# A change to a kernel

A Trainium2 kernel in raw Bass. Each change is traced through the code before it is run; then its result is given, and at the end why.

## The inputs

From the reference program:

~~~python
D_MODEL = 1024
BATCH = 1
SEQ = 128
DEPTH = 2
DEC_BATCH = 1
DEC_SEQ = 256
PAST_LEN = 128
GRID_W = 64
CHUNK = 128
Q_BLOCK = 128
SGU_GROUPS = 4
SGU_WIDTH = 256
MLA_HEADS = 4
MLA_Q_LORA = 256
MLA_KV_LORA = 128
MLA_NOPE = 64
MLA_ROPE = 32
MLA_V = 64
NA_HEADS = 4
NA_HEAD_DIM = 64
NA_WIN_ROWS = 8
NA_WIN_COLS = 16
DIFF_HEADS = 4
DIFF_QK_DIM = 64
DIFF_V_DIM = 2 * DIFF_QK_DIM
N_BRANCHES = 4
PEER_HEADS = 8
PEER_N_KEYS = 128
PEER_N_EXPERTS = PEER_N_KEYS * PEER_N_KEYS
PEER_KEY_DIM = 256
PEER_TOPK = 16
PEER_TOKEN_BLOCK = 128
ROPE_THETA = 10000.0
LN_EPS = 1e-6
NEG_BIG = -1e30
DEEPNORM_ALPHA = (2 * DEPTH) ** 0.25
DEEPNORM_BETA = (8 * DEPTH) ** -0.25
SPLITS = (SGU_WIDTH, SGU_WIDTH,
          MLA_Q_LORA, MLA_KV_LORA, MLA_ROPE,
          NA_HEADS * NA_HEAD_DIM, NA_HEADS * NA_HEAD_DIM, NA_HEADS * NA_HEAD_DIM,
          DIFF_HEADS * 2 * DIFF_QK_DIM, DIFF_HEADS * 2 * DIFF_QK_DIM, DIFF_HEADS * DIFF_V_DIM)
IN_WIDTH = sum(SPLITS)
~~~

The reference program's inputs, by name, type and shape:

~~~text
x_prompt: float32 [1, 128, 1024]
x_sample: float32 [1, 256, 1024]
cache_mla_ckv: float32 [1, 2, 128, 128]
cache_mla_krope: float32 [1, 2, 128, 32]
cache_na_k: float32 [1, 2, 128, 4, 64]
cache_na_v: float32 [1, 2, 128, 4, 64]
cache_diff_k: float32 [1, 2, 128, 4, 128]
cache_diff_v: float32 [1, 2, 128, 4, 128]
c: float32 [1, 1024]
c_ctx: float32 [1024]
w_mod: float32 [2, 1024, 6144]
b_mod: float32 [2, 6144]
w_in: float32 [2, 1024, 3232]
sgu_norm_g: float32 [2, 256]
sgu_w: float32 [2, 4, 128, 128]
sgu_b: float32 [2, 4, 128]
mla_q_norm_g: float32 [2, 256]
mla_w_uq: float32 [2, 256, 384]
mla_kv_norm_g: float32 [2, 128]
mla_w_ukv: float32 [2, 128, 512]
na_rpb: float32 [2, 4, 15, 31]
diff_lambda_q1: float32 [2, 64]
diff_lambda_k1: float32 [2, 64]
diff_lambda_q2: float32 [2, 64]
diff_lambda_k2: float32 [2, 64]
diff_norm_g: float32 [2, 128]
w_branch_a: float32 [2, 256, 1024]
w_branch_b: float32 [2, 256, 1024]
w_branch_c: float32 [2, 256, 1024]
w_branch_d: float32 [2, 512, 1024]
w_gate: float32 [2, 1024, 4096]
b_gate: float32 [2, 4096]
w_out: float32 [2, 1024, 1024]
ln1_g: float32 [2, 1024]
ln1_b: float32 [2, 1024]
peer_w_q: float32 [2, 1024, 2048]
peer_subkeys: float32 [2, 8, 2, 128, 128]
peer_u: float32 [2, 16384, 1024]
peer_v: float32 [2, 16384, 1024]
ln2_g: float32 [2, 1024]
ln2_b: float32 [2, 1024]
~~~

## The kernel

This version passes the check below. Parts that the changes do not touch are left out, as marked.

~~~python
from contextlib import ExitStack
import math
import numpy as np
import concourse.bass as bass
from concourse import mybir
F32 = mybir.dt.float32
I32 = mybir.dt.int32
U32 = mybir.dt.uint32
ALU = mybir.AluOpType
ACT = mybir.ActivationFunctionType
AX = mybir.AxisListType
P = 128
D = 1024
KD = D // P
DEPTH = 2
NT = 3
GRID_W = 64
EPS = 1e-6
ALPHA = (2 * DEPTH) ** 0.25
HEADS = 4
NOPE, ROPE, MV = 64, 32, 64
MQK = NOPE + ROPE
NA_D = 64
DQK, DV = 64, 128
PH, TOPK, NKEYS = 8, 16, 128
NEXP = NKEYS * NKEYS
KSEL = PH * TOPK
NEG_BIG = -1e30
LOWEST = -3.0e38
IN_W = 3232
AU, AV, CQ, CKV, KR, NQ, NK, NV, DQ, DK, DVO = 0, 256, 512, 768, 896, 928, 1184, 1440, 1696, 2208, 2720
C_CKV, C_KR, C_NK, C_NV, C_DK, C_DV, C_W = 0, 128, 160, 416, 672, 1184, 1696
OUT_A, OUT_B, OUT_C, OUT_D = 0, 256, 512, 768
# ... lines 34 to 36 left out
W_SLOT = 1024
W_RING = 6
TT_FIRST = [0, 3, 7, 11]
B_NQ, B_NK, B_DQ, B_DK, TT_BLOCKS = 3, 5, 7, 11, 15
TT_SRC = [[CQ, CQ + 128, CKV], [NQ, NQ + 128, NK, NK + 128],
          [DQ + 128 * i for i in range(4)], [DK + 128 * i for i in range(4)]]
TT_CACHE = {0: [(2, C_CKV)], 1: [(2, C_NK), (3, C_NK + 128)], 3: [(i, C_DK + 128 * i) for i in range(4)]}
BRANCH_K = [2, 2, 2, 4]
HEAD_LAG = 2
P_BUFS = 6
SMALL_UQ, SMALL_KV = 0, 1
S_UKV, S_SW = 0, 512
STAGES = [(0, (0,)), (0, (1, 2)), (1, (0,)), (1, (1, 2))]
LATENT, CONTEXT = (1, 3), (0, 2)
EXPERT_TILES = [(0, 0), (0, 1), (0, 2), (1, 0), (1, 1), (1, 2)]
TILE_NO = {lt: n for n, lt in enumerate(EXPERT_TILES)}
TILES = len(EXPERT_TILES)
ALL_EXPERTS = KSEL * TILES
SMALL = 8
TIGHT, TOGETHER = (0, 3), (4, 5)
PAIR = 2
STEP_EXPERTS = [tuple(range(e, e + PAIR)) for e in range(0, ALL_EXPERTS, PAIR)]
ALL_STEPS = len(STEP_EXPERTS)
STEP_OF = {e: g for g, es in enumerate(STEP_EXPERTS) for e in es}
FIRST_STEP = [STEP_OF[KSEL * n] for n in range(TILES)] + [ALL_STEPS]
def done_at(apart, packed):
    out = []
    for g, es in enumerate(STEP_EXPERTS):
        n = es[0] // KSEL
        at = g + (packed if n in TOGETHER else apart)
        out.append(max(at, out[-1] + (g == FIRST_STEP[n])) if out else at)
    return out
GELU_AT, WTS_AT, DIAG_AT, SUM_AT = done_at(1, 1), done_at(2, 1), done_at(3, 2), done_at(4, 2)
PLACES = SUM_AT[-1] + 1
def steps_at(when):
    out = [[] for _ in range(PLACES)]
    for p, g in enumerate(when):
        out[g].append(p)
    return out
GELU_IN, WTS_IN, DIAG_IN, SUM_IN = steps_at(GELU_AT), steps_at(WTS_AT), steps_at(DIAG_AT), steps_at(SUM_AT)
V_LAG = 6
U_SMALL, V_SMALL, U_MORE, V_MORE = 4, 7, 5, 5
RINGS = U_SMALL + V_SMALL
MORE = 5
PACKED = RINGS // 2 + MORE
CELLS = RINGS + 2 * MORE
MORE_AT = 13184
def row_slots():
    slot, use, before, uses, last = {}, {}, {}, {}, {}
    for n in range(TILES):
        for k in range(KSEL):
            e = KSEL * n + k
            if n not in TOGETHER:
                more = n not in TIGHT
                cu, cv = k % (U_SMALL + U_MORE * more), k % (V_SMALL + V_MORE * more)
                cu = cu if cu < U_SMALL else RINGS + cu - U_SMALL
                cv = U_SMALL + cv if cv < V_SMALL else RINGS + U_MORE + cv - V_SMALL
                takes = [("u", e, cu, (cu,)), ("v", e, cv, (cv,))]
            else:
                c = 2 * ((k + RINGS // 2) % PACKED)
                takes = [("uv", e, CELLS + c // 2, (c, c + 1) if c < RINGS - 1 else (c + 1, c + 2))]
# ... lines 98 to 105 left out
ROW_SLOT, ROW_USE, ROW_BEFORE = row_slots()
def rows_of_dot(e):
    return ("uv" if e // KSEL in TOGETHER else "u", e)
def rows_of_sum(e):
    return ("uv" if e // KSEL in TOGETHER else "v", e)
M_BANKS = 6
HEAD_GROUPS = 4
HG = PH // HEAD_GROUPS
TOPK_PIECES = 15
BEST_PIECE = 11
def spread(ap, axis, n):
    shape = list(ap.shape)
    shape[axis] = n
    return ap.broadcast_to(shape)
def heads_of(m):
    return [(i, kind, h) for kind in "BCD" for i in range(len(STAGES[m][1])) for h in range(HEADS)]
def head_step(m, w):
    heads = heads_of(m)
    scores = [("s", m, w, n) for n in range(2 if heads[w][1] == "D" else 1)] if w < len(heads) else []
    pt = [("pt", m, w - HEAD_LAG)] if 0 <= w - HEAD_LAG < len(heads) else []
    o = [("o", m, w - HEAD_LAG - 1)] if w > HEAD_LAG else []
    return scores, pt + o
def branch_items(m, b):
    ot = [("ot", m, b, k) for k in range(BRANCH_K[b])]
    out = []
    for half in range(2):
        gates = [("gate", m, b, 4 * half + n) for n in range(4)]
        products = [("br", m, b, 4 * half + n) for n in range(4)]
        if half == 0:
            out += {0: ot, 3: gates + ot}.get(b, ot + gates) + products
        else:
            out += gates + products
    if b == 3:
        out[len(out) // 2:len(out) // 2] = [("ln1_rows", m)] + [("gb", m, q) for q in range(2)]
    return out
def gates_first(m):
    return [("gate", m, 0, n) for n in range(4)]
def middle_order(m):
    heads = heads_of(m)
    per = len(heads) // 3
    for w in range(len(heads) + HEAD_LAG + 1):
        p = min(w // per, 2)
        i = w - p * per
        scores, rest = head_step(m, w)
        if i == 0:
# ... lines 151 to 154 left out
            for n, x in enumerate(late):
                share[wait + n * (steps - wait) // len(late)].append(x)
        yield from scores
        yield from share[i]
        yield from rest
def mod_stage(l):
    return CONTEXT[l]
def modt(l, j):
    return ("modt", mod_stage(l), j, l)
def mod_by_vector(l, j):
    return l == 0 and j >= 4
def mod_items(l, parts):
    out, parts = [], list(parts)
    for n, j in enumerate(parts):
        if mod_by_vector(l, j):
            out += [("macc", mod_stage(l), j, k, l) for k in range(2)] + [modt(l, j)]
        else:
            out += [("mod", mod_stage(l), j, l)] + ([modt(l, parts[n - 1])] if n else [])
    return out if mod_by_vector(l, parts[-1]) else out + [modt(l, parts[-1])]
def stage_items(m):
    l, tiles = STAGES[m]
    T = len(tiles)
# ... lines 177 to 209 left out
    def proj(j):
        return [("proj", 1, j, i) for i in range(len(latent))]
# ... lines 212 to 226 left out
WORK = work()
PLACE = {x: n for n, x in enumerate(WORK)}
def cost(x):
    T = len(STAGES[x[1]][1])
    return {"mod": 7, "modt": 1, "macc": 6, "hT": 1, "proj": 7, "norms": 12 * T, "gate": 1.8 * T, "sgu": 1, "tt": 1,
            "mq": 2, "kv": 1, "mqt": 1, "mkt": 1, "s": 1.5, "pt": 1, "o": 1, "ot": 1, "br": 0.6 * T, "outs": 8, "gb": 1.5,
            "mix": 7, "ln1": 9, "h2T": 2, "h2": 1, "pq": 1.8 * T, "ps": 1, "topk": 12 / HEAD_GROUPS}.get(x[0], 0)
def deal(first, last, steps):
    total = sum(cost(x) for x in WORK[first:last])
    out, done, n = [], 0.0, first
    for i in range(len(steps)):
        while n < last and done < total * (i + 1) / len(steps):
            done += cost(WORK[n])
            n += 1
        out.append(n)
    return out
# ... lines 243 to 255 left out
        first, last = PLACE[("topk", m + 1, 0, 1, 2)], begin[min(m + 3, 4)]
# ... lines 257 to 263 left out
def finish_items(n):
    return [("fsum", n)] + [("fg", n, q) for q in range(2)] + [("fin", n)] + [("fl", n, q) for q in range(4)]
FINISH_AT = {SUM_AT[FIRST_STEP[n + 1] - 1]: n for n in range(TILES)}
def program():
    at, g, out = schedule(), 0, []
    for place in range(len(WORK) + 1):
        while g < len(at) and at[g] <= place:
            out.append(("step", g))
            if g in FINISH_AT:
                out += finish_items(FINISH_AT[g])
            g += 1
        out += WORK[place:place + 1]
    return out
PROGRAM = program()
LATENT_SHARE = {"proj": (1, 1), "mix": (1, 1), "pq": (1, 1), "gate": (1, 1), "br": (1, 1), "ps": (1, 1), "h2": (1, 1),
                "s": (2, 3), "pt": (2, 3), "o": (2, 3), "ot": (2, 3), "tt": (2, 3), "kv": (2, 3), "mqt": (2, 3), "mkt": (2, 3)}
def vector_sums():
    at, out = schedule(), []
    for e in range(ALL_EXPERTS):
        k, place = e % KSEL, at[SUM_AT[STEP_OF[e]]]
        x = WORK[place] if place < len(WORK) else ("end", -1)
        n, of = LATENT_SHARE.get(x[0], (0, 1)) if x[1] in LATENT else (0, 1) if x[0] in ("topk", "norms", "ln1") else (1, 4)
        out.append(SMALL <= k and (k + 1) * n // of > k * n // of)
    return out
VECTOR_SUM = vector_sums()
def by_vector(e):
    return VECTOR_SUM[e]
SUM_NO, _sums = [], {True: 0, False: 0}
for _e in range(ALL_EXPERTS):
    SUM_NO.append(_sums[by_vector(_e)])
    _sums[by_vector(_e)] += 1
def sums_before(e, vector):
    return sum(by_vector(i) == vector for i in range(e))
XN_NO, _made = {}, 0
# ... lines 298 to 305 left out
EXPERT_WORK = ("step", "fsum", "fg", "fin", "fl")
FIXED_BY = {"proj": "a", "gate": "a", "sgu": "v", "mq": "v", "kv": "a", "mqt": "v", "mkt": "a", "pt": "a", "ot": "a",
# ... lines 308 to 322 left out
NO_PSUM = ("begin", "macc", "norms", "outs", "ln1_rows", "ln1", "topk", "step", "fsum", "fin")
ITEMS = [x for x in PROGRAM if x[0] not in NO_PSUM]
INDEX = {x: n for n, x in enumerate(ITEMS)}
EVAC_BY = [evacuator(x) for x in ITEMS]
EVAC_COUNT = []
# ... lines 328 to 331 left out
ROWS = [x[1:] for x in WORK if x[0] == "s"]
ROW_NO = {x: n for n, x in enumerate(ROWS)}
LOCAL = {x: n - ROW_NO[(x[0], 0, 0)] for n, x in enumerate(ROWS)}
D_HEADS = [x for x in ROWS if heads_of(x[0])[x[1]][1] == "D" and x[2] == 0]
C_HEADS = [x for x in ROWS if heads_of(x[0])[x[1]][1] == "C" and x[0] in LATENT]
SLOTS = []
# ... lines 338 to 357 left out
SLOT_OF = {s: n for n, s in enumerate(SLOTS)}
HEAD_SLOTS = W_RING + RINGS * D // W_SLOT
HEAD_LAST = max(n for n, s in enumerate(SLOTS) if s[1] == 0)
# ... lines 361 to 391 left out
PACK = ([("mod", j, q) for j in range(12) for q in range(4)] + [("in", j, q) for j in range(7) for q in range(4)]
# ... lines 393 to 395 left out
PACK_OF = {s: n for n, s in enumerate(PACK)}
def slot_width(s):
    if s[0] == "small" and s[2] == SMALL_UQ:
        return 768
    if s[0] == "in":
        return 2 * min(512, IN_W - 512 * s[2])
    return W_SLOT
class Views:
    def __init__(self, work, words, T, base):
# ... lines 405 to 408 left out
        def take(n):
            at[0] += n
            return at[0] - n
        def region(o, n):
            assert o + n <= words
            return work[:, o:o + n]
# ... lines 415 to 462 left out
        small = cands + 2048
        assert HG * 256 <= 1024 and (base or small + 896 <= MORE_AT)
        self.S = [region(scores + 2048 * i, 2048).rearrange("p (c n) -> p c n", c=16) for i in range(T)]
        self.cand, self.eq = region(cands, 1024), region(cands + 1024, 1024)
# ... lines 467 to 472 left out
M_WORDS = 25952
HEAD_BASE = 10560
def build(nc, a, outs):
    with ExitStack() as ctx:
        def sb(name, words, dt=F32):
            return ctx.enter_context(nc.sbuf_tensor(name, [P, words], dt))
        def sem(name):
            return ctx.enter_context(nc.semaphore(name))
# ... lines 481 to 486 left out
        wring = sb("wring", W_RING * W_SLOT)
        stat = sb("stat", 256)
        pstat = sb("pstat", 32)
        work = sb("work", M_WORDS)
        i16 = sb("i16", 256, U32)[:, :].rearrange("p (c k) -> p c k", c=16)
        bi = sb("bi", 256, U32)[:, :].rearrange("p (r n) -> p r n", r=2)
        gates = sb("gates", NT * KSEL)
        experts = sb("experts", NT * KSEL, I32)
        h2a = sb("h2a", D)
        acc = sb("acc", D)
        wdiag = sb("wdiag", SMALL * P)[:, :].rearrange("p (j n) -> p j n", j=SMALL)
        dots = sb("dots", SMALL)
        acts = sb("acts", SMALL)
        wts = sb("wts", SMALL)
        ring = sb("ring", RINGS * D)
        psum = ctx.enter_context(nc.psum_tensor("psum", [P, 8, 512], F32))
        ident = consts[:, K_ID:K_ID + P]
        ones = consts[:, K_ON:K_ON + 1]
        VIEW = [Views(work, M_WORDS, len(tiles), 0 if m else HEAD_BASE) for m, (_, tiles) in enumerate(STAGES)]
        def pair_of_rows(key):
            c = 2 * (ROW_SLOT[key] - CELLS) * D
            return ring[:, c:c + 2 * D] if c + 2 * D <= RINGS * D else work[:, MORE_AT + c - 2 * (RINGS // 2) * D:MORE_AT + c - 2 * (RINGS // 2) * D + 2 * D]
        def row(what, e):
            if e // KSEL not in TOGETHER:
                c = ROW_SLOT[(what, e)] * D
                return ring[:, c:c + D] if c < RINGS * D else work[:, MORE_AT + c - RINGS * D:MORE_AT + c - RINGS * D + D]
            both = pair_of_rows(("uv", e))
            return both[:, 0:D] if what == "u" else both[:, D:2 * D]
        def weights(n, width):
            p = W_PLACE[n]
            if p < W_RING:
                return wring[:, p * W_SLOT:p * W_SLOT + width]
            return ring[:, (p - W_RING) * W_SLOT:(p - W_RING) * W_SLOT + width]
        def h2_of(t):
            return h2a[:, :] if t == 0 else VIEW[LATENT[0]].h2[:, t - 1, :]
        setup_loaded, silu_done = sem("setup_loaded"), sem("silu_done")
        psum_full, dve_evac, act_evac, probs_ready = sem("psum_full"), sem("dve_evac"), sem("act_evac"), sem("probs_ready")
        w_ready = [sem(f"w_ready{i}") for i in range(HEAD_SLOTS)]
        part_used = sem("part_used")
        rows_in, cache_in, bias_in, ln1_in = (sem(n) for n in ("rows_in", "cache_in", "bias_in", "ln1_in"))
        stored, y_stored = sem("stored"), sem("y_stored")
        dve_step = sem("dve_step")
        macc_ready, xn_ready, norms_ready, new_ready, kb_ready = (
            sem(n) for n in ("macc_ready", "xn_ready", "norms_ready", "new_ready", "kb_ready"))
        cols_ready = sem("cols_ready")
        lam_in, lam_out, sq_in, sq_out, psq_in, psq_out = (sem(n) for n in ("lam_in", "lam_out", "sq_in", "sq_out", "psq_in", "psq_out"))
        negmax_ready, weights_ready = sem("negmax_ready"), sem("weights_ready")
        outs_ready, merge_done, x_ready = sem("outs_ready"), sem("merge_done"), sem("x_ready")
        best_ready, gate_exp, experts_ready = sem("best_ready"), sem("gate_exp"), sem("experts_ready")
        got = [sem(f"got{i}") for i in range(CELLS + PACKED)]
        dots_ready, gelu_ready, wts_ready, diags_made, rows_added, rows_acc = (
            sem(n) for n in ("dots_ready", "gelu_ready", "wts_ready", "diags_made", "rows_added", "rows_acc"))
        sums_ready, sums_free = sem("sums_ready"), sem("sums_free")
        def bank(name):
            return psum[:, INDEX[name] % M_BANKS, :]
        def full(eng, name):
            eng.wait_ge(psum_full, INDEX[name] + 1)
        def evacuated(eng, name):
            n = INDEX[name]
            eng.wait_ge({"v": dve_evac, "a": act_evac, "p": probs_ready}[EVAC_BY[n]], probs_count(name) if EVAC_BY[n] == "p" else EVAC_COUNT[n])
        def probs_count(name):
            return ROW_NO[name[1:]] + 1
        def all_evacuated(eng, names_):
            for who in "va":
                last = [n for n in names_ if EVAC_BY[INDEX[n]] == who]
                if last:
                    evacuated(eng, max(last, key=lambda n: INDEX[n]))
        def key_blocks(m):
            return list(range(VIEW[m].blocks))
        with nc.Block() as block:
            @block.sync
            def _(sp):
# ... lines 559 to 565 left out
                for n, s in enumerate(SLOTS):
# ... lines 567 to 576 left out
                    sp.dma_start(weights(n, width), a["wpack"][l, PACK_OF[key], :, 0:width]).then_inc(w_ready[W_PLACE[n]], 16)
                for n, (l, t) in enumerate(EXPERT_TILES):
                    if l == DEPTH - 1:
                        sp.wait_ge(x_ready, n + 1)
# ... lines 581 to 584 left out
            def _(pe):
                pe.wait_ge(setup_loaded, 16 * 7)
                pe.wait_ge(silu_done, 1)
                def slot(s, k):
                    n = SLOT_OF[s]
                    pe.wait_ge(w_ready[W_PLACE[n]], 16 * W_USE[n])
                    return weights(n, slot_width(s)).rearrange("p (k n) -> p k n", k=k)
                def room(name):
                    if INDEX[name] >= M_BANKS:
                        evacuated(pe, ITEMS[INDEX[name] - M_BANKS])
                    return bank(name)
                def expert_step(g):
                    for e in [e for p in SUM_IN[g] for e in STEP_EXPERTS[p] if not by_vector(e)]:
                        if e % KSEL == 0 and e:
                            pe.wait_ge(sums_free, e // KSEL)
                        pe.wait_ge(got[ROW_SLOT[rows_of_sum(e)]], 16 * ROW_USE[rows_of_sum(e)])
                        pe.wait_ge(diags_made, SUM_NO[e] + 1)
                        for q in range(2):
                            last = nc.tensor.matmul(psum[:, 6 + q, :], wdiag[:, SUM_NO[e] % SMALL, :], row("v", e)[:, 512 * q:512 * (q + 1)],
                                                    start=(e % KSEL == 0), stop=False)
                        last.then_inc(rows_added, 1)
                def expert_work(it):
                    kind, n = it[0:2]
                    if kind == "step":
                        expert_step(n)
                    elif kind == "fsum":
                        pe.wait_ge(rows_acc, sums_before(KSEL * (n + 1), True))
                        for q in range(2):
                            last = nc.tensor.matmul(psum[:, 6 + q, :], ident, acc[:, 512 * q:512 * (q + 1)], start=False, stop=True)
                        last.then_inc(sums_ready, 1)
                    elif kind in ("fg", "fl"):
                        l, t = EXPERT_TILES[n]
                        q = it[2]
                        out = room(it)
                        if kind == "fg":
                            evacuated(pe, modt(l, 11))
                        c = min(t, 1)
                        for k in range(4):
                            col = modT[l][:, 40 + 4 * q + k, c:c + 1] if kind == "fg" else cols[:, l, C_L2 + 4 * q + k:C_L2 + 4 * q + k + 1]
                            last = nc.tensor.matmul(out[:, k * P:(k + 1) * P], spread(col, 1, P), ident, start=True, stop=True)
                        last.then_inc(psum_full, 1)
                for it in PROGRAM:
# ... lines 627 to 632 left out
                    T, N = v.T, v.N
# ... lines 634 to 754 left out
                    elif kind == "kv":
# ... lines 756 to 758 left out
                        nc.tensor.matmul(out, v.TT[:, 2, b * P:(b + 1) * P], small[:, S_UKV:S_UKV + 512],
                                         start=True, stop=True).then_inc(psum_full, 1)
                    elif kind == "mqt":
                        i = it[2]
# ... lines 763 to 775 left out
                    elif kind == "s":
# ... lines 777 to 788 left out
                        else:
                            lo = 64 * n
                            q, k = v.TT[lo:lo + 64, B_DQ + h, i * P:(i + 1) * P], v.TT[lo:lo + 64, B_DK + h, 0:nk]
                        nc.tensor.matmul(out[:, 0:nk], q, k, start=True, stop=True).then_inc(psum_full, 1)
                    elif kind == "pt":
                        w = it[2]
# ... lines 795 to 850 left out
                    elif kind == "ps":
                        i, q = it[2:]
                        out = room(it)
                        sub = slot(("sub", m, q // 2), 8)
                        if (i, q) == (0, 0):
                            all_evacuated(pe, [("pq", m, c) for c in range(16)])
                        for n in range(4):
                            c = 4 * q + n
                            last = nc.tensor.matmul(out[:, n * P:(n + 1) * P], v.qT[:, c, i * P:(i + 1) * P], sub[:, c % 8, :], start=True, stop=True)
                        last.then_inc(psum_full, 1)
            @block.scalar
            def _(act):
                act.wait_ge(setup_loaded, 16 * 7)
                nc.scalar.activation(silu, silu, ACT.Silu).then_inc(silu_done, 1)
                def taken(ins):
                    return ins.then_inc(act_evac, 1)
                sq, psq = [0], [0]
                def square_roots(width, scale):
                    sq[0] += 1
                    act.wait_ge(sq_in, sq[0])
                    nc.scalar.activation(stat[:, 16:16 + width], stat[:, 0:width], ACT.Sqrt,
                                         bias=consts[:, K_EPS:K_EPS + 1], scale=scale).then_inc(sq_out, 1)
                def expert_step(g):
                    for p in GELU_IN[g]:
                        es = STEP_EXPERTS[p]
                        act.wait_ge(dots_ready, es[-1] + 1)
                        s = es[0] % SMALL
                        nc.scalar.activation(acts[:, s:s + len(es)], dots[:, s:s + len(es)], ACT.Gelu).then_inc(gelu_ready, 1)
                    for p in DIAG_IN[g]:
                        act.wait_ge(wts_ready, p + 1)
                        for e in STEP_EXPERTS[p]:
                            if by_vector(e):
                                continue
                            d = SUM_NO[e]
                            if d >= SMALL:
                                act.wait_ge(rows_added, d - SMALL + 1)
                            nc.scalar.activation(wdiag[:, d % SMALL, :], ident, ACT.Identity, scale=wts[:, e % SMALL:e % SMALL + 1])\
                                .then_inc(diags_made, 1)
                def expert_work(it):
                    kind, n = it[0:2]
                    if kind == "step":
                        expert_step(n)
                    elif kind == "fg":
                        q = it[2]
                        if q == 0:
                            act.wait_ge(sums_ready, n + 1)
                        full(act, it)
                        taken(nc.scalar.copy(acc[:, 512 * q:512 * (q + 1)], bank(it)))
                    elif kind == "fin":
                        psq[0] += 1
                        act.wait_ge(psq_in, psq[0])
                        nc.scalar.activation(pstat[:, 1:2], pstat[:, 0:1], ACT.Sqrt, bias=consts[:, K_EPS:K_EPS + 1]).then_inc(psq_out, 1)
                def shift_scale(it, sh, sc):
                    kind, m, i, q = it
                    l, tiles = STAGES[m]
                    c = min(tiles[0], 1)
                    full(act, it)
                    evacuated(act, modt(l, 3 if kind == "hT" else 9))
                    for k in range(4):
                        n = 4 * q + k
                        last = nc.scalar.activation(VIEW[m].hT[:, n, i * P:(i + 1) * P], bank(it)[:, k * P:(k + 1) * P], ACT.Identity,
                                                    bias=modT[l][:, sh + n, c:c + 1], scale=modT[l][:, sc + n, c:c + 1])
                    taken(last)
                for it in PROGRAM:
# ... lines 915 to 920 left out
                    T, N = v.T, v.N
                    if kind == "begin":
                        if m in CONTEXT:
                            if m:
                                full(act, ("ps", m - 1, len(STAGES[m - 1][1]) - 1, 3))
                            act.dma_start(rows[:, :], a["rows"][l:l + 1, 0:R_L1G].broadcast_to([P, R_L1G])).then_inc(rows_in, 16)
                        square_roots(T, 1.0)
# ... lines 928 to 930 left out
                    elif kind == "mod" and EVAC_BY[INDEX[it]] == "a":
# ... lines 932 to 934 left out
                        else:
                            act.wait_ge(experts_ready, HEAD_GROUPS * TILE_NO[(l, 0)])
                            act.wait_ge(cols_ready, DEPTH)
                        taken(nc.scalar.copy(v.modacc[0:2, it[2] % 2, :], bank(it)[0:2, :]))
                    elif kind == "modt" and EVAC_BY[INDEX[it]] == "a":
# ... lines 940 to 942 left out
                        for n in range(4):
                            last = nc.scalar.activation(modT[l_][:, 4 * j + n, :], bank(it)[:, 2 * n:2 * n + 2], ACT.Identity,
                                                        bias=cols[:, l_, C_BM + 4 * j + n:C_BM + 4 * j + n + 1])
                        taken(last)
# ... lines 947 to 951 left out
                    elif kind == "norms":
                        if m in LATENT:
                            act.wait_ge(experts_ready, HEAD_GROUPS * (TILE_NO[(l, 0)] + 1))
                            if l:
                                act.wait_ge(x_ready, 3)
# ... lines 957 to 959 left out
                        if m in CONTEXT:
                            act.wait_ge(lam_in, l + 1)
                            nc.scalar.activation(stat[:, 48:50], stat[:, 46:48], ACT.Exp).then_inc(lam_out, 1)
                            act.wait_ge(new_ready, l + 1)
                            for n, (c, width) in enumerate([(CKV, 128), (KR, 32), (NK, 256), (NV, 256), (DK, 512), (DVO, 512)]):
                                act.dma_start(outs[2 + n][l], v.proj[:, 0, c:c + width]).then_inc(stored, 16)
                    elif kind == "gate":
# ... lines 967 to 973 left out
                        elif i == 0:
                            act.wait_ge(cols_ready, DEPTH)
                            evacuated(act, modt(l, 9))
                        taken(nc.scalar.activation(v.sg[:, n % 4, :], bank(it)[:, 0:N], ACT.Tanh, scale=0.5,
                                                   bias=cols[:, l, C_BG + i:C_BG + i + 1]))
                    elif kind == "tt" and it[3]:
# ... lines 980 to 995 left out
                    elif kind == "s":
# ... lines 997 to 1003 left out
                        if what == "C" and m in LATENT:
                            src, scale = v.nbs[:, C_HEADS.index((m, w, 0)) % 2, 0:nk], 1.0
                        else:
                            src, scale = bank(it)[:, 0:nk], (MQK if what == "B" else 64) ** -0.5
                        nc.scalar.activation(v.PB[r % P_BUFS][:, 0:nk], src, ACT.Exp, bias=stat[:, 64 + r:65 + r], scale=scale,
                                             accum_out=stat[:, 112 + r:113 + r]).then_inc(probs_ready, 1)
                    elif kind == "pt":
                        w = it[2]
# ... lines 1012 to 1042 left out
                    elif kind == "topk" and it[4] == BEST_PIECE:
                        t = tiles[it[2]]
                        act.wait_ge(best_ready, HEAD_GROUPS * TILE_NO[(l, t)] + it[3] + 1)
                        gt = gates[:, t * KSEL + it[3] * HG * TOPK:t * KSEL + (it[3] + 1) * HG * TOPK]
                        nc.scalar.activation(gt, gt, ACT.Exp).then_inc(gate_exp, 1)
            @block.vector
            def _(dve):
                dve.wait_ge(setup_loaded, 16 * 7)
                steps = [0]
                def step(ins):
                    steps[0] += 1
                    ins.then_inc(dve_step, 1)
                def sync():
                    dve.wait_ge(dve_step, steps[0])
                def link(ins):
                    step(ins)
                    sync()
                def taken(ins):
                    return ins.then_inc(dve_evac, 1)
                sq, psq = [0], [0]
                def roots(width):
                    sync()
                    sq[0] += 1
                    dve.sem_inc(sq_in, 1)
                    dve.wait_ge(sq_out, sq[0])
                    link(nc.vector.reciprocal(stat[:, 32:32 + width], stat[:, 16:16 + width]))
                bn = stat[:, 160:256]
                def mean_var(slot_, src, width):
                    nb = (width + 511) // 512
                    part = bn[:, 12 * (slot_ % 3):12 * (slot_ % 3) + 6 * nb]
                    for i in range(nb):
                        step(nc.vector.bn_stats(part[:, 6 * i:6 * i + 6], src[:, i * (width // nb):(i + 1) * (width // nb)]))
                    sync()
                    link(nc.vector.bn_aggr(bn[:, 36 + 2 * slot_:38 + 2 * slot_], part))
                    step(nc.vector.tensor_copy(stat[:, slot_:slot_ + 1], bn[:, 37 + 2 * slot_:38 + 2 * slot_]))
                def expert_step(g):
                    for e in [e for p in SUM_IN[g] for e in STEP_EXPERTS[p] if by_vector(e)]:
                        add_row(e)
                    if g < ALL_STEPS:
                        n = STEP_EXPERTS[g][0] // KSEL
                        l, t = EXPERT_TILES[n]
                        if g == FIRST_STEP[n]:
                            m = [n_ for n_, (l_, ts) in enumerate(STAGES) if l_ == l and t in ts][0]
                            evacuated(dve, ("h2", m, STAGES[m][1].index(t), 0))
                            evacuated(dve, ("h2", m, STAGES[m][1].index(t), 1))
                        for e in STEP_EXPERTS[g]:
                            u, key = row("u", e), rows_of_dot(e)
                            dve.wait_ge(got[ROW_SLOT[key]], 16 * ROW_USE[key])
                            nc.vector.tensor_tensor_reduce(u, u, h2_of(t), 1.0, 0.0, ALU.mult, ALU.add,
                                                           dots[:, e % SMALL:e % SMALL + 1]).then_inc(dots_ready, 1)
                    for p in WTS_IN[g]:
                        e, size = STEP_EXPERTS[p][0], len(STEP_EXPERTS[p])
                        s, tk = e % SMALL, EXPERT_TILES[e // KSEL][1] * KSEL + e % KSEL
                        dve.wait_ge(gelu_ready, p + 1)
                        if e >= SMALL:
                            dve.wait_ge(diags_made, sums_before(e - SMALL + size, False))
                        if e >= SMALL and sums_before(e - SMALL + size, True):
                            dve.wait_ge(rows_acc, sums_before(e - SMALL + size, True))
                        nc.vector.tensor_tensor(wts[:, s:s + size], acts[:, s:s + size], gates[:, tk:tk + size], ALU.mult).then_inc(wts_ready, 1)
                def add_row(e):
                    n, w, v_row = e // KSEL, wts[:, e % SMALL:e % SMALL + 1], row("v", e)
                    dve.wait_ge(wts_ready, STEP_OF[e] + 1)
                    dve.wait_ge(got[ROW_SLOT[rows_of_sum(e)]], 16 * ROW_USE[rows_of_sum(e)])
                    if SUM_NO[e] == sums_before(KSEL * n, True):
                        if n:
                            dve.wait_ge(sums_ready, n)
                        ins = nc.vector.tensor_scalar(acc[:, :], v_row, w, None, ALU.mult)
                    else:
                        dve.wait_ge(rows_acc, SUM_NO[e])
                        ins = nc.vector.scalar_tensor_tensor(out=acc[:, :], in0=v_row, scalar=w, in1=acc[:, :], op0=ALU.mult, op1=ALU.add)
                    ins.then_inc(rows_acc, 1)
                def expert_work(it):
                    kind, n = it[0:2]
                    if kind == "step":
                        expert_step(n)
                        return
                    l, t = EXPERT_TILES[n]
                    xt = x[:, t, :]
                    if kind == "fg":
                        q = it[2]
                        if q == 0:
                            dve.wait_ge(sums_ready, n + 1)
                        evacuated(dve, it)
                        link(nc.vector.tensor_tensor(psum[:, 6 + q, :], psum[:, 6 + q, :], acc[:, 512 * q:512 * (q + 1)], ALU.mult))
                        xs = x[:, t, 512 * q:512 * (q + 1)]
                        link(nc.vector.scalar_tensor_tensor(out=xs, in0=xs, scalar=ALPHA, in1=psum[:, 6 + q, :], op0=ALU.mult, op1=ALU.add))
                        if q:
                            dve.sem_inc(sums_free, 1)
                    elif kind == "fin":
                        for i in range(2):
                            step(nc.vector.bn_stats(pstat[:, 8 + 6 * i:14 + 6 * i], xt[:, 512 * i:512 * (i + 1)]))
                        sync()
                        link(nc.vector.bn_aggr(pstat[:, 20:22], pstat[:, 8:20]))
                        link(nc.vector.tensor_copy(pstat[:, 0:1], pstat[:, 21:22]))
                        psq[0] += 1
                        dve.sem_inc(psq_in, 1)
                        dve.wait_ge(psq_out, psq[0])
                        link(nc.vector.reciprocal(pstat[:, 2:3], pstat[:, 1:2]))
                    elif kind == "fl":
                        q = it[2] % 2
                        xs = xt[:, 512 * q:512 * (q + 1)]
                        full(dve, it)
                        if it[2] < 2:
                            ins = nc.vector.scalar_tensor_tensor(out=xs, in0=xs, scalar=pstat[:, 20:21], in1=bank(it), op0=ALU.subtract, op1=ALU.mult)
                        else:
                            evacuated(dve, ("fl", n, q))
                            ins = nc.vector.scalar_tensor_tensor(out=xs, in0=xs, scalar=pstat[:, 2:3], in1=bank(it), op0=ALU.mult, op1=ALU.add)
                        taken(ins)
                        if it[2] == 3:
                            evacuated(dve, it)
                            dve.sem_inc(x_ready, 1)
                def normalised(m, i, k):
                    nc.vector.tensor_scalar(VIEW[m].xn[:, i, :], x[:, STAGES[m][1][i], :], bn[:, 36 + 2 * k:37 + 2 * k], stat[:, 32 + k:33 + k],
                                            ALU.subtract, ALU.mult).then_inc(xn_ready, 1)
                def shift_scale(it, sh, sc):
                    kind, m, i, q = it
                    l, tiles = STAGES[m]
                    c = min(tiles[0], 1)
                    full(dve, it)
                    evacuated(dve, modt(l, 3 if kind == "hT" else 9))
                    for k in range(4):
                        n = 4 + k
                        last = nc.vector.tensor_scalar(VIEW[m].hT[:, n, i * P:(i + 1) * P], bank(it)[:, k * P:(k + 1) * P],
                                                       modT[l][:, sc + n, c:c + 1], modT[l][:, sh + n, c:c + 1], ALU.mult, ALU.add)
                    taken(last)
# ... lines 1168 to 1188 left out
                def rotate(dst, src, t, groups, half, kc, ks, hold):
                    cs = spread(consts[:, kc + (t - 1) * half:kc + t * half].unsqueeze(1), 1, groups)
                    sn = spread(consts[:, ks + (t - 1) * half:ks + t * half].unsqueeze(1), 1, groups)
                    x1, x2 = src[:, :, 0:half], src[:, :, half:2 * half]
                    bufs = [hold[:, i * groups * half:(i + 1) * groups * half].rearrange("p (g n) -> p g n", g=groups) for i in range(4)]
                    for b_, (u, w) in zip(bufs, [(x1, cs), (x2, sn), (x2, cs), (x1, sn)]):
                        step(nc.vector.tensor_tensor(b_, u, w, ALU.mult))
                    sync()
                    step(nc.vector.tensor_tensor(dst[:, :, 0:half], bufs[0], bufs[1], ALU.subtract))
                    return nc.vector.tensor_tensor(dst[:, :, half:2 * half], bufs[2], bufs[3], ALU.add)
                def norms(m):
                    v, (l, tiles) = VIEW[m], STAGES[m]
                    T = v.T
# ... lines 1202 to 1236 left out
                    if m in CONTEXT:
# ... lines 1238 to 1241 left out
                        sync()
                        link(nc.vector.tensor_reduce(stat[:, 46:48], rows[:, R_LAM:R_LAM + 256].rearrange("p (i n) -> p i n", i=2)[:, :, 0:64],
                                                     AX.X, ALU.add))
                        dve.sem_inc(lam_in, 1)
                        dve.wait_ge(lam_out, l + 1)
                        link(nc.vector.tensor_tensor(stat[:, 50:51], stat[:, 49:50], stat[:, 48:49], ALU.subtract))
                        link(nc.vector.tensor_tensor(stat[:, 51:52], stat[:, 50:51], cols[:, l, C_LI:C_LI + 1], ALU.subtract))
                        link(nc.vector.tensor_scalar(rows[:, R_DG:R_DG + P], rows[:, R_DG:R_DG + P], cols[:, l, C_LI + 1:C_LI + 2], None, ALU.mult))
                def ln1(m, i):
                    v, (l, tiles) = VIEW[m], STAGES[m]
                    xt = x[:, tiles[i], :]
                    if i == 0:
                        dve.wait_ge(ln1_in, 16 * (m + 1))
                    mean_var(0, xt, D)
                    roots(1)
                    link(nc.vector.scalar_tensor_tensor(out=xt, in0=xt, scalar=bn[:, 36:37], in1=v.ln1[:, 0:D], op0=ALU.subtract, op1=ALU.mult))
                    link(nc.vector.scalar_tensor_tensor(out=xt, in0=xt, scalar=stat[:, 32:33], in1=v.ln1[:, D:2 * D], op0=ALU.mult, op1=ALU.add))
                    mean_var(0, xt, D)
                    roots(1)
                    normalised(m, i, 0)
# ... lines 1262 to 1281 left out
                def top_experts(m, i, g):
                    v, (l, tiles) = VIEW[m], STAGES[m]
                    t = tiles[i]
                    h0, n0 = g * HG, g * HG * TOPK
                    nc_, nh = slice(2 * h0, 2 * h0 + 2 * HG), slice(n0, n0 + HG * TOPK)
                    cand, v16, i16f, best = v.cand[:, 0:256 * HG], v.v16, v.i16f, v.best
                    eq, selA, selB = v.eq[:, 0:256 * HG], v.selA[:, nh], v.selB[:, nh]
                    if g == 0:
                        all_evacuated(dve, [("ps", m, i, q) for q in range(4)])
                    yield from top16(2 * HG, lambda c: v.S[i][:, 2 * h0 + c, :], lambda c: v16[:, 2 * h0 + c, :], lambda c: i16[:, 2 * h0 + c, :])
                    yield
                    step(nc.vector.tensor_copy(i16f[:, nc_, :], i16[:, nc_, :]))
                    vv = v16.rearrange("p (h m) k -> p h m k", m=2)
                    for h in range(HG):
                        step(nc.vector.tensor_tensor(cand[:, 256 * h:256 * (h + 1)].rearrange("p (a b) -> p a b", a=16),
                                                     spread(vv[:, h0 + h, 0, :].unsqueeze(2), 2, 16),
                                                     spread(vv[:, h0 + h, 1, :].unsqueeze(1), 1, 16), ALU.add))
                    sync()
                    yield
                    bv = bi[:, 0, :].rearrange("p (h k) -> p h k", h=PH)
                    yield from top16(HG, lambda h: cand[:, 256 * h:256 * (h + 1)], lambda h: best[:, h0 + h, :], lambda h: bv[:, h0 + h, :])
                    yield
                    gt = gates[:, t * KSEL + n0:t * KSEL + n0 + HG * TOPK].rearrange("p (h k) -> p h k", h=HG)
                    bg = best[:, h0:h0 + HG, :]
                    nc.vector.tensor_tensor(gt, bg, spread(bg[:, :, 0:1], 2, TOPK), ALU.subtract).then_inc(best_ready, 1)
                    link(nc.vector.tensor_scalar(bi[:, 1, nh], bi[:, 0, nh], 4, None, ALU.logical_shift_right))
                    link(nc.vector.tensor_copy(selA, bi[:, 1, nh]))
                    link(nc.vector.tensor_scalar(bi[:, 1, nh], bi[:, 0, nh], 15, None, ALU.bitwise_and))
                    link(nc.vector.tensor_copy(selB, bi[:, 1, nh]))
                    yield
                    iota = spread(consts[:, K_IO:K_IO + 16].unsqueeze(1), 1, HG * TOPK)
                    ii = i16f.rearrange("p (h m) k -> p h m k", m=2)
                    for k, sel in ((0, selA), (1, selB)):
                        e3 = eq.rearrange("p (n k) -> p n k", n=HG * TOPK)
                        link(nc.vector.tensor_tensor(e3, spread(sel.unsqueeze(2), 2, 16), iota, ALU.is_equal))
                        for h in range(HG):
                            eh = eq[:, 256 * h:256 * (h + 1)].rearrange("p (n k) -> p n k", n=TOPK)
                            step(nc.vector.tensor_tensor(eh, eh, spread(ii[:, h0 + h, k, :].unsqueeze(1), 1, TOPK), ALU.mult))
                        sync()
                        link(nc.vector.tensor_reduce(sel, e3, AX.X, ALU.add))
                        yield
                    link(nc.vector.scalar_tensor_tensor(out=selA, in0=selA, scalar=float(NKEYS), in1=selB, op0=ALU.mult, op1=ALU.add))
                    link(nc.vector.tensor_scalar(selA, selA, cols[:, l, C_LO:C_LO + 1], None, ALU.add))
                    nc.vector.tensor_copy(experts[:, t * KSEL + n0:t * KSEL + n0 + HG * TOPK], selA).then_inc(experts_ready, 1)
                    dve.wait_ge(gate_exp, HEAD_GROUPS * TILE_NO[(l, t)] + g + 1)
                    link(nc.vector.tensor_reduce(stat[:, 0:HG], gt, AX.X, ALU.add))
                    link(nc.vector.reciprocal(stat[:, 32:32 + HG], stat[:, 0:HG]))
                    link(nc.vector.tensor_tensor(gt, gt, spread(stat[:, 32:32 + HG].unsqueeze(2), 2, TOPK), ALU.mult))
                    yield
                for l in range(DEPTH):
                    for lo in (8, 32):
                        c = cols[:, l, C_BM + lo:C_BM + lo + 8]
                        step(nc.vector.tensor_scalar(c, c, 1.0, None, ALU.add))
                    c = cols[:, l, C_BG:C_BG + 32]
                    nc.vector.tensor_scalar(c, c, 0.5, None, ALU.mult).then_inc(cols_ready, 1)
                sync()
                choosing = {}
                for it in PROGRAM:
                    if it[0] in EXPERT_WORK:
                        expert_work(it)
                        continue
                    kind, m = it[0], it[1]
                    v = VIEW[m]
                    l, tiles = STAGES[m]
                    T, N = v.T, v.N
                    if kind == "begin":
                        if l:
                            dve.wait_ge(x_ready, max(TILE_NO[(l - 1, t)] for t in tiles) + 1)
                        for i in range(T):
# ... lines 1351 to 1359 left out
                    elif kind == "modt" and EVAC_BY[INDEX[it]] == "v":
                        j, l_ = it[2:]
                        full(dve, it)
                        taken(nc.vector.tensor_tensor(modT[l_][:, 4 * j:4 * j + 4, :], bank(it)[:, 0:8].rearrange("p (n c) -> p n c", c=2),
                                                      spread(cols[:, l_, C_BM + 4 * j:C_BM + 4 * j + 4].unsqueeze(2), 2, 2), ALU.add))
                    elif kind in ("hT", "h2T"):
                        if it[3] == 1:
# ... lines 1367 to 1387 left out
                    elif kind == "mq":
                        i = it[2]
                        if i == 0:
                            if m in LATENT:
                                dve.wait_ge(cache_in, 16 * (l + 1))
                            for b in range(v.blocks):
                                src = spread((v.cache[:, C_KR:C_KR + 32] if b == T else v.proj[:, b, KR:KR + 32]).unsqueeze(1), 1, HEADS)
                                step(nc.vector.tensor_copy(v.KB[:, b, :, NOPE:MQK], src))
                            sync()
# ... lines 1397 to 1416 left out
                    elif kind == "s":
# ... lines 1418 to 1423 left out
                        if what == "C" and m in LATENT:
# ... lines 1425 to 1431 left out
                            evacuated(dve, it)
                            nc.vector.tensor_reduce(nm, v.nbs[:, c % 2, :], AX.X, ALU.max, negate=True).then_inc(negmax_ready, 1)
                        else:
                            link(nc.vector.tensor_reduce(nm, bank(it)[:, 0:nk], AX.X, ALU.max, negate=True))
# ... lines 1436 to 1517 left out
            def _(pool):
                pool.wait_ge(setup_loaded, 16 * 7)
                def ask(what, e):
                    key = (what, e)
                    for was, b in ROW_BEFORE[key]:
                        if was == "u":
                            pool.wait_ge(dots_ready, b + 1)
                        else:
                            pool.wait_ge(rows_acc if by_vector(b) else rows_added, SUM_NO[b] + 1)
                    at = EXPERT_TILES[e // KSEL][1] * KSEL + e % KSEL
                    index = bass.IndirectOffsetOnAxis(ap=experts[:, at:at + 1], axis=0)
# ... lines 1529 to 1534 left out
                for n in range(TILES):
# ... lines 1536 to 1539 left out
                    for k in range(KSEL):
                        e = KSEL * n + k
                        if k % (HG * TOPK) == 0:
                            pool.wait_ge(experts_ready, e // (HG * TOPK) + 1)
                        if n in TOGETHER:
                            ask("uv", e)
# ... lines 1546 to 1550 left out
_OUTS = [(1, 128, 1024), (1, 256, 1024), (2, 128, 128), (2, 128, 32), (2, 128, 256), (2, 128, 256), (2, 128, 512), (2, 128, 512)]
_SHAPES = [(1, 128, 1024), (1, 256, 1024), (1, 2, 128, 128), (1, 2, 128, 32), (1, 2, 128, 4, 64), (1, 2, 128, 4, 64),
           (1, 2, 128, 4, 128), (1, 2, 128, 4, 128)]
def shape_constants():
# ... lines 1555 to 1560 left out
    c[:, K_MA:K_MA + 256] = np.tile(np.where(inside, 0.0, NEG_BIG), (2, 4))
# ... lines 1562 to 1567 left out
        row, cc = (tok // GRID_W).astype(np.float32), (tok % GRID_W).astype(np.float32)
# ... lines 1569 to 1575 left out
    def put(key, block):
        pack[:, PACK_OF[key], :, 0:block.shape[-1]] = block
    def rows_of(w, col, width, k0, nk):
        block = w[:, k0 * P:(k0 + nk) * P, col:col + width].reshape(DEPTH, nk, P, width)
        return block.transpose(0, 2, 1, 3).reshape(DEPTH, P, nk * width)
# ... lines 1581 to 1625 left out
def kernel(**inputs):
    import concourse.bacc as _bacc
    from concourse.bass_utils import run_bass_kernel_spmd as _run
    nc = _bacc.Bacc("TRN2", target_bir_lowering=False, num_devices=1)
    arrays = {f"in_{n}": w for n, w in layouts({k: np.asarray(w) for k, w in inputs.items()}).items()}
    a = {n[3:]: nc.dram_tensor(n, w.shape, F32, kind="ExternalInput").ap() for n, w in arrays.items()}
    outs = [nc.dram_tensor(f"out_{i}", s, F32, kind="ExternalOutput").ap() for i, s in enumerate(_OUTS)]
    build(nc, a, outs)
    r = _run(nc, [arrays], core_ids=[0])
    return tuple(r.results[0][f"out_{i}"].reshape(s) for i, s in enumerate(_SHAPES))
~~~

## The check

Each version is built for the chip and then run in the instruction-level simulator with its race detector on. The run must end, and the outputs must be finite and agree with the reference within bounds. A version can fail by a data race, a semaphore race, a deadlock, NaN or inf, wrong values, a read of memory that it has not written, or a refusal by the build. The simulator fills memory that was never written with NaN and refuses most reads of bytes that still belong to an earlier tile.

## Change 1, to the kernel above

~~~diff
--- before.py
+++ after.py
@@ -66,14 +66,14 @@
         at = g + (packed if n in TOGETHER else apart)
         out.append(max(at, out[-1] + (g == FIRST_STEP[n])) if out else at)
     return out
-GELU_AT, WTS_AT, DIAG_AT, SUM_AT = done_at(1, 1), done_at(2, 1), done_at(3, 2), done_at(4, 2)
+WTS_AT, DIAG_AT, SUM_AT = done_at(1, 1), done_at(2, 2), done_at(3, 2)
 PLACES = SUM_AT[-1] + 1
 def steps_at(when):
     out = [[] for _ in range(PLACES)]
     for p, g in enumerate(when):
         out[g].append(p)
     return out
-GELU_IN, WTS_IN, DIAG_IN, SUM_IN = steps_at(GELU_AT), steps_at(WTS_AT), steps_at(DIAG_AT), steps_at(SUM_AT)
+WTS_IN, DIAG_IN, SUM_IN = steps_at(WTS_AT), steps_at(DIAG_AT), steps_at(SUM_AT)
 V_LAG = 6
 U_SMALL, V_SMALL, U_MORE, V_MORE = 4, 7, 5, 5
 RINGS = U_SMALL + V_SMALL
@@ -532,7 +532,7 @@
         lam_in, lam_out, sq_in, sq_out, psq_in, psq_out = (sem(n) for n in ("lam_in", "lam_out", "sq_in", "sq_out", "psq_in", "psq_out"))
         negmax_ready, weights_ready = sem("negmax_ready"), sem("weights_ready")
         outs_ready, merge_done, x_ready = sem("outs_ready"), sem("merge_done"), sem("x_ready")
-        best_ready, gate_exp, experts_ready = sem("best_ready"), sem("gate_exp"), sem("experts_ready")
+        best_ready, gate_exp, gates_ready, experts_ready = (sem(n) for n in ("best_ready", "gate_exp", "gates_ready", "experts_ready"))
         got = [sem(f"got{i}") for i in range(CELLS + PACKED)]
         dots_ready, gelu_ready, wts_ready, diags_made, rows_added, rows_acc = (
             sem(n) for n in ("dots_ready", "gelu_ready", "wts_ready", "diags_made", "rows_added", "rows_acc"))
@@ -871,7 +871,7 @@
                     nc.scalar.activation(stat[:, 16:16 + width], stat[:, 0:width], ACT.Sqrt,
                                          bias=consts[:, K_EPS:K_EPS + 1], scale=scale).then_inc(sq_out, 1)
                 def expert_step(g):
-                    for p in GELU_IN[g]:
+                    for p in WTS_IN[g]:
                         es = STEP_EXPERTS[p]
                         act.wait_ge(dots_ready, es[-1] + 1)
                         s = es[0] % SMALL
@@ -886,6 +886,16 @@
                                 act.wait_ge(rows_added, d - SMALL + 1)
                             nc.scalar.activation(wdiag[:, d % SMALL, :], ident, ACT.Identity, scale=wts[:, e % SMALL:e % SMALL + 1])\
                                 .then_inc(diags_made, 1)
+                    for p in WTS_IN[g]:
+                        es = STEP_EXPERTS[p]
+                        act.wait_ge(gelu_ready, p + 1)
+                        act.wait_ge(gates_ready, es[0] // (HG * TOPK) + 1)
+                        if es[0] >= SMALL and sums_before(es[-1] + 1 - SMALL, True):
+                            act.wait_ge(rows_acc, sums_before(es[-1] + 1 - SMALL, True))
+                        for e in es:
+                            s, tk = e % SMALL, EXPERT_TILES[e // KSEL][1] * KSEL + e % KSEL
+                            last = nc.scalar.activation(wts[:, s:s + 1], acts[:, s:s + 1], ACT.Identity, scale=gates[:, tk:tk + 1])
+                        last.then_inc(wts_ready, 1)
                 def expert_work(it):
                     kind, n = it[0:2]
                     if kind == "step":
@@ -1090,15 +1100,6 @@
                             dve.wait_ge(got[ROW_SLOT[key]], 16 * ROW_USE[key])
                             nc.vector.tensor_tensor_reduce(u, u, h2_of(t), 1.0, 0.0, ALU.mult, ALU.add,
                                                            dots[:, e % SMALL:e % SMALL + 1]).then_inc(dots_ready, 1)
-                    for p in WTS_IN[g]:
-                        e, size = STEP_EXPERTS[p][0], len(STEP_EXPERTS[p])
-                        s, tk = e % SMALL, EXPERT_TILES[e // KSEL][1] * KSEL + e % KSEL
-                        dve.wait_ge(gelu_ready, p + 1)
-                        if e >= SMALL:
-                            dve.wait_ge(diags_made, sums_before(e - SMALL + size, False))
-                        if e >= SMALL and sums_before(e - SMALL + size, True):
-                            dve.wait_ge(rows_acc, sums_before(e - SMALL + size, True))
-                        nc.vector.tensor_tensor(wts[:, s:s + size], acts[:, s:s + size], gates[:, tk:tk + size], ALU.mult).then_inc(wts_ready, 1)
                 def add_row(e):
                     n, w, v_row = e // KSEL, wts[:, e % SMALL:e % SMALL + 1], row("v", e)
                     dve.wait_ge(wts_ready, STEP_OF[e] + 1)
@@ -1326,7 +1327,7 @@
                     dve.wait_ge(gate_exp, HEAD_GROUPS * TILE_NO[(l, t)] + g + 1)
                     link(nc.vector.tensor_reduce(stat[:, 0:HG], gt, AX.X, ALU.add))
                     link(nc.vector.reciprocal(stat[:, 32:32 + HG], stat[:, 0:HG]))
-                    link(nc.vector.tensor_tensor(gt, gt, spread(stat[:, 32:32 + HG].unsqueeze(2), 2, TOPK), ALU.mult))
+                    nc.vector.tensor_tensor(gt, gt, spread(stat[:, 32:32 + HG].unsqueeze(2), 2, TOPK), ALU.mult).then_inc(gates_ready, 1)
                     yield
                 for l in range(DEPTH):
                     for lo in (8, 32):
~~~

### Trace

1. The hunks in order.
 - Schedule: `GELU_AT` and `GELU_IN` go. `WTS_AT` becomes (1,1), `DIAG_AT` (2,2), `SUM_AT` (3,2).
 - Semaphores: `gates_ready` is added.
 - ScalarE `expert_step`: Gelu runs over `WTS_IN`. A new last loop writes `wts` from `acts` and `gates`, and increments `wts_ready`.
 - VectorE `expert_step`: the `wts` product is removed with its waits on `gelu_ready`, `diags_made` and `rows_acc`.
 - `top_experts`: the last gate scaling increments `gates_ready` in place of `link`.

2. Schedule values. For an apart tile, step g has wts at g+1, diag at g+2, sum at g+3. Step 0 gives 1, 2, 3 and step 63 gives 64, 65, 66. Crossing from tile 3 (apart) to tile 4 (packed), with f the first step of tile 4: the sum of f-1 is at f+2, so the sum of f is at max(f+2, f+2+1) = f+3. Step f+1 gets max(f+3, f+3) = f+3. Diag of f is at f+2, no later than its sum. `PLACES = SUM_AT[-1] + 1` still covers the lists, since SUM is the latest of the three.

3. Can the ScalarE order deadlock? At place g it runs Gelu of p=g-1, then diag of p=g-2 with `act.wait_ge(wts_ready, p + 1)`, then wts of p=g-1. Diag of p=0 at place 2 needs `wts_ready` 1, given at place 1. Middle, p=30: wts at 31, diag at 32. Last, p=383: wts at 384, diag at 385. The awaited product is always in an earlier ScalarE step. `act.wait_ge(dots_ready, es[-1] + 1)` at place g needs dots of step g-1, which VectorE issues in its step g-1.

4. VectorE waits back on ScalarE in `add_row`: `dve.wait_ge(wts_ready, STEP_OF[e] + 1)`. In a packed tile it runs at place g for p=g-2, whose wts is at ScalarE place g-1 and needs dots of g-2. These precede the waiting instruction on VectorE. The new `rows_acc` wait for p asks for vector sums through `es[-1]-8`, step p-4, summed at place p-1 at most p; wts of p is at p+1. No cycle appears.

5. Gate counts. `gates_ready` rises once per (tile, group), four per tile. For expert 0 the wait is 1; for 32, 2; for 400, 13; for 767, 24 = 4 x 6. The increment is on the scaling instruction itself, so it means completion. It stands shortly after the `experts_ready` increment, which Pool needs before it can fetch those rows, with only the `gate_exp` exchange, the `tensor_reduce` and the `reciprocal` between. The read of `gates` by ScalarE is ordered after its write.

6. New operands: `activation` with a `[P,1]` SBUF scale and Identity into SBUF is a form already used for `wdiag`. The Trainium skill's "ScalarE: Activation LUTs" gives `func(scale * in + bias)` with a per-partition pointer scale, and the product acts*gates is what VectorE computed. Bytes and dtypes agree.

7. Same-engine reads on ScalarE. `acts` written by Gelu and read by the product: closed by `act.wait_ge(gelu_ready, p + 1)`. `wts` written and read by diag as scale: closed by `wts_ready`, which sits on the second expert's activation; that queue is strict FIFO, and the first expert's write precedes it. Overwriting `wts` slot s for p+4 after diag p read it has a FIFO queue and several instructions between, among them diags p+1 and p+2, with waits on later `wts_ready` values. Vector readers of the slot are covered by `rows_acc`: for e=16,17 it asks for the vector sums below 10.

8. Overwriting `acts` by Gelu p+4 after product p read it: diag p waited for `wts_ready` p+1 at place p+2, and Gelu p+4 is at p+5. Ordered.

9. The removed VectorE block also carried `dve.wait_ge(gelu_ready, p + 1)`. Who else depended on it? `dots` has eight columns: `dots[:, e % SMALL:e % SMALL + 1]`. VectorE writes e=8 and 9 in step 4 over columns 0 and 1, which the Gelu of step 0 reads on ScalarE. Before the change, the product of p=g-2 in step g made VectorE wait for `gelu_ready` g-1. By the dots of step 4 it had already waited, in step 3, for Gelus of steps 0 and 1. That wait ordered the `dots` reuse.

10. What orders it now? Apart from the `evacuated(dve, ...)` on `h2` at a tile's first step, the remaining VectorE wait in the step on ScalarE's results is `add_row`, reached only `if by_vector(e)`. In a step g the sum step is g-3; if it has a vector expert, `wts_ready` g-2 covers the Gelus through g-3, hence g-4. This closes the question wherever vector sums are dense.

11. Where are they absent? `SMALL <= k` excludes k=0..7 of every tile, and `(0, 1) if x[0] in ("topk", "norms", "ln1")` gives `k * 0 // 1`, never greater, so no sum placed at a topk, norms or ln1 item goes to VectorE. At step 4 the sums are experts 2 and 3, both below 8: no `add_row`, no wait.

12. Do the row fetches order it? The dot waits on `got` of the u row. For tile 0 the u ring has four slots, and the Pool wait for a former u occupant is `dots_ready`, an increment by VectorE itself. Pool also asks for v rows, seven slots with `V_LAG = 6`; if u of e follows v of about e-6, that implies the sum of about e-13. Its diag was issued one step after Gelu of that step, so Gelus through about e-11 are covered, not e-8. Exact interleaving is in lines left out of the Pool program and `row_slots`. For e=8 there is no former v occupant at all.

13. Packed tiles: the slot of e was held by e-10 within the tile, so `got` implies the sum of e-10, whose diag follows the Gelu of e-8 on ScalarE. With the `fin` exchange `psq_out` near the tile start, tiles 4 and 5 look ordered. The fault lies in the apart tiles 0 to 3.

14. Could other VectorE items between steps supply an order? An `evacuated(dve, ...)` on a ScalarE item or a PSUM bank reuse chain can do so by chance. During topk pieces VectorE touches no PSUM: `topk` is in `NO_PSUM`. The pieces of one group meet ScalarE only at `dve.wait_ge(gate_exp, ...)` in the last of 15. A run of pieces with more than a few steps in it leaves the columns unguarded, and vector sums are off precisely there. The placing is in `schedule` and `stage_items`, partly left out, so the exact step cannot be named.

15. The removed `link` at the gate scaling: it still reads `stat[:, 32:32 + HG]`, and the next writer is a later VectorE instruction behind a later `link` or `sync`, whose wait on a later VectorE instruction's `dve_step` covers the scaling. Layer 1 rewrites `gates` only after `x_ready` of that tile, which follows its sums and so ScalarE's products. Closed.

16. Weighing. Schedule, counts, operands and gate ordering hold. The one lost order is VectorE's rewrite of a `dots` column against ScalarE's Gelu read eight experts earlier, in stretches without vector sums. Eight columns give slack in time but no wait. The forecast is a data race on `dots` in tiles 0 to 3; what remains open is whether unseen interleaved work orders every such pair.

Verdict before the run: it fails with a data race (chance of passing: 25 in 100).

### Result

The version failed with a data race.

~~~text
RaceCondition: Single-core race (core 0)
WRITE(dots) without proper synchronization with prior op READ(dots) which is Activation instruction #155, but this WRITE is only synchronized with Activation instructions through #154.
Prior Instruction I-9141 : ACT Activation wait:S[dots_ready]>=8 out=[dt.float32@acts_set+6:[[8, 128], [1, 2]]] in=[dt.float32@dots_set+6:[[8, 128], [1, 2]], 0, 1, 0] func=ActivationFunctionType.Gelu  update:S[gelu_ready]++1
Current Instruction I-15547 : DVE TENSOR_TENSOR_REDUCE wait:S[got2]>=64 out=[dt.float32@ring_set+2048:[[11264, 128], [1, 1024]], dt.float32@dots_set+6:[[8, 128], [1, 1]]] in=[dt.float32@ring_set+2048:[[11264, 128], [1, 1024]], dt.float32@h2a_set:[[1024, 128], [1, 1024]], 0, 1] isa_opcode=174 verify=True op_name=TENSOR_TENSOR_REDUCE rd1_en=True subdim=0 shape=CustomDveShape.TTSS imm2=0.0 row=1 perf_max=0 stateful=False 
~~~

## Trying a fix

Step 9 found this fault and step 11 explains its opening. The DVE write waiting on `got2` >= 64 is expert 14, `dots` column 6; the Activation read #155 is the Gelu of experts 6 and 7, whose `dots_ready` wait is 8. VectorE needs `gelu_ready` 4 there.

~~~diff
--- before.py
+++ after.py
@@ -1096,4 +1096,6 @@
                             evacuated(dve, ("h2", m, STAGES[m][1].index(t), 0))
                             evacuated(dve, ("h2", m, STAGES[m][1].index(t), 1))
+                        if g >= SMALL // PAIR:
+                            dve.wait_ge(gelu_ready, g - SMALL // PAIR + 1)
                         for e in STEP_EXPERTS[g]:
                             u, key = row("u", e), rows_of_dot(e)
~~~

Step 7 now waits for `gelu_ready` 4, and step 383 for 380: each time the Gelu four steps back, which last read the two columns. ScalarE issues it at place g-3, needing dots of g-4, so no cycle arises. The main risk is another VectorE to ScalarE order that the removed waits supplied by chance in left-out lines. Chance of passing: 77 in 100.

The patched version passed the check.

The run confirms that the added wait orders each `dots` write after the Gelu that last read its column; the patched version was not run on a chip. The patch cures the fault, and its count is the exact one needed. It gives up only VectorE's freedom to start dots more than four steps past the last finished Gelu. A wait at the end of the preceding VectorE step, where the product stood, would also do.

## Why change 1 failed

The deciding rule comes from the message and from the Trainium skill's page on the architecture: engines run independently and synchronize only through semaphores. Before the change, the weight product's wait on `gelu_ready`, at the end of each VectorE step, also kept the `dots` columns from being rewritten early. A late ScalarE on a chip could therefore read the newer dot product, though this was not run.

The trace in hindsight. Steps 9 to 11 decided it. The result settles the doubt left in steps 14 and 16: other work does not order every pair. The printed pair is in tile 0, but it is not the example of step 9.

Step 13 is false at "the sum of e-10, whose diag follows": a sum by VectorE skips the diag, and its `wts_ready` wait covers Gelus only through that step. Packed tiles were not proved safe; the patched version makes VectorE wait there too. Step 12 has the same gap at "Its diag was issued one step after Gelu of that step", but it makes the cover older still and leaves its conclusion intact. Step 14 is too strong at "meet ScalarE only at `dve.wait_ge(gate_exp, ...)`": group 0 also runs `all_evacuated` on the `ps` items, whose evacuator is unseen. Steps 12 and 14 rested partly on left-out lines.

To carry over. When a computation moves to another engine, list for each wait that leaves with it every reused buffer it also guarded. Then check that a remaining wait, or a chain of waits, orders each rewrite after its earlier readers, also on steps where conditional work is absent.
